# A change to a kernel

A Trainium2 kernel in raw Bass. Each change is traced through the code before it is run; then its result is given, and at the end why.

## The inputs

From the reference program:

~~~python
D_MODEL = 1024
BATCH = 1
SEQ = 512
DEPTH = 2
DEC_BATCH = 8
DEC_SEQ = 1
PAST_LEN = 1024
PAGE_SIZE = 128
N_HEADS = 16
HEAD_DIM = 64
KV_HEADS_A = 4
KV_HEADS_B = 2
G_A = N_HEADS // KV_HEADS_A
G_B = N_HEADS // KV_HEADS_B
IDX_HEADS = 8
IDX_DIM = 64
TOPK_MAX = 256
WINDOW = 128
Q_BLOCK = 128
N_BUCKETS = 32
MAX_DISTANCE = 128
D_FF = 4 * D_MODEL
ALPHA = (2 * DEPTH) ** 0.25
BETA = (8 * DEPTH) ** -0.25
N_A_LAYERS = (DEPTH + 1) // 2
N_B_LAYERS = DEPTH // 2
LN_EPS = 1e-5
NEG = -1e30
ATTN_SCALE = HEAD_DIM ** -0.5
IDX_SCALE = IDX_HEADS ** -0.5 * IDX_DIM ** -0.5
A_SIZES = [N_HEADS * HEAD_DIM, KV_HEADS_A * HEAD_DIM, KV_HEADS_A * HEAD_DIM, IDX_HEADS * IDX_DIM, IDX_DIM, IDX_HEADS]
A_IN = sum(A_SIZES)
A_SPLIT_POINTS = [int(c) for c in np.cumsum(A_SIZES)[:-1]]
B_SIZES = [N_HEADS * HEAD_DIM, KV_HEADS_B * HEAD_DIM, KV_HEADS_B * HEAD_DIM]
B_IN = sum(B_SIZES)
B_SPLIT_POINTS = [int(c) for c in np.cumsum(B_SIZES)[:-1]]
~~~

The reference program's inputs, by name, type and shape:

~~~text
x_prompt: float32 [1, 512, 1024]
x_sample: float32 [8, 1, 1024]
cache_k: float32 [1, 80, 128, 4, 64]
cache_v: float32 [1, 80, 128, 4, 64]
cache_idx_k: float32 [1, 80, 128, 64]
state_win_k: float32 [1, 8, 128, 2, 64]
state_win_v: float32 [1, 8, 128, 2, 64]
page_table: int32 [8, 8]
rel_bias_table: float32 [32, 16]
a_w_in: float32 [1, 1024, 2120]
a_w_out: float32 [1, 1024, 1024]
a_idx_ln_g: float32 [1, 64]
a_idx_ln_b: float32 [1, 64]
b_w_in: float32 [1, 1024, 1280]
b_w_out: float32 [1, 1024, 1024]
b_sink: float32 [1, 16]
ln1_g: float32 [2, 1024]
ln1_b: float32 [2, 1024]
ln2_g: float32 [2, 1024]
ln2_b: float32 [2, 1024]
mlp_w1: float32 [2, 1024, 4096]
mlp_w2: float32 [2, 4096, 1024]
~~~

## The kernel

This version passes the check below. Parts that the changes do not touch are left out, as marked.

~~~python
from contextlib import ExitStack
import math
import numpy as np
import concourse.bass as bass
from concourse import mybir
F32 = mybir.dt.float32
F32R = mybir.dt.float32r
I32 = mybir.dt.int32
ALU = mybir.AluOpType
ACT = mybir.ActivationFunctionType
AXX = mybir.AxisListType.X
P = 128
D = 1024
KT = D // P
SEQ, DB = 512, 8
TOK = SEQ + DB
TG = TOK // 2
NH, HD = 16, 64
PAST, PAGE = 1024, 128
NPG = PAST // PAGE
POOL_PAGES = 80
IDXH = 8
TOPK_P, TOPK_S = 128, 256
NB_, MAXD = 32, 128
ALPHA = (2 * 2) ** 0.25
NEG = -1e30
TAKEN = -3.0e38
EPS = 1e-5
QSCALE = HD ** -0.5
ISCALE = IDXH ** -0.5 * HD ** -0.5
QT = SEQ // P
NATW = HD + IDXH + 256
PAIRS = NH // 2
A_IN, A_OUT, MLP0, B_IN, B_OUT, MLP1, U_END = 0, 14, 22, 86, 96, 104, 168
CHUNKS = 4
SKEW = 768
# ... lines 37 to 49 stand in the diff
    return KV_PLACE[n], 16 * (NPG * len(mine) - by_sp), 16 * by_sp
def kv_before(n):
    return max([m + 1 for m in range(n) if KV_PLACE[m] == KV_PLACE[n]], default=0)
# ... lines 53 to 58 left out
        self.steps = []
# ... lines 60 to 64 left out
        self.n0 = 0
# ... lines 66 to 68 left out
def bucket(dist):
    n = np.maximum(np.asarray(dist), 0)
    exact = NB_ // 2
    nf = np.maximum(n, exact).astype(np.float32)
    large = exact + (np.log(nf / np.float32(exact)) / np.float32(math.log(MAXD / exact))
                     * np.float32(NB_ - exact)).astype(np.int32)
# ... lines 75 to 81 stand in the diff
    i, j = np.arange(P)[:, None], np.arange(P)[None, :]
    c[:, C_ID:C_ID + P] = np.eye(P)
    c[:, C_ONE:C_ONE + P] = 1.0 / D
    c[:, C_CAUS:C_CAUS + P] = np.where(j <= i, 0.0, NEG)
    dist = i + P - np.arange(2 * P)[None, :]
# ... lines 87 to 96 stand in the diff
        base = nc.sbuf_base
        usable = nc.sbuf_usable_end
        def place(name, shape, dt=F32, at=None):
            n = int(np.prod(shape[1:]))
            if at is None:
                at = words[0]
                words[0] += (n + 7) // 8 * 8
            off = (base + 31) // 32 * 32 + 4 * at
            assert off + 4 * n <= usable, (name, off + 4 * n, usable)
            return nc.alloc_sbuf_tensor_at(name, shape, dt, offset=off)
        def sem(name):
            return ctx.enter_context(nc.semaphore(name))
        UQ = place("UQ", [P, 14, TOK])
        YA = place("YA", [P, KT, TOK], at=6 * TOK)
# ... lines 111 to 113 left out
        XH = place("XH", [P, KT, TOK], F32R)
        XL = place("XL", [P, KT, TOK], F32R)
        KVR = place("KVR", [P, 3, NPG, 256], at=xw)
        BT = place("BT", [P, NH, 512], at=xw + 16640)
        KVB = place("KVB", [P, 4, NPG, 256], at=xw + 16640)
        VNEW = place("VNEW", [1, DB, 256], at=xw + 3 * 2048)
        hw = words[0]
        HH = place("HH", [P, KT, TOK], F32R)
# ... lines 122 to 127 stand in the diff
        OV = place("OV", [NH, DB, 256], at=hw + 4104 + 1032)
        KVI = place("KVI", [P, 2, NPG, 256], at=hw)
        MK = place("MK", [P, QT, 512], F32R, at=0)
        PD = place("PD", [P, 1025], at=hw + 4096)
        PDW = place("PDW", [P, P], at=hw + 7344)
        KW = place("KW", [P, DB, 129], at=hw + 6304)
        words[0] = xw + 16640 + NH * 512
# ... lines 135 to 137 left out
        rw = words[0]
        RL = place("RL", [P, TOK])
        S32 = place("S32", [P, TOK])
        PTD = place("PTD", [P, NPG, P], at=rw)
        NAT = place("NAT", [P, 5, NATW])
# ... lines 143 to 149 stand in the diff
        RS = place("RS", [P, 2, 512], at=ww + 1536)
        VW = place("VW", [P, DB, P], at=ww)
# ... lines 152 to 159 left out
        CST = place("CST", [P, C_END])
# ... lines 161 to 164 left out
        TREP = place("TREP", [NB_, P])
        LNP = place("LNP", [P, 4, 2, KT])
# ... lines 167 to 173 stand in the diff
        KST = place("KST", [P, 5, 6])
        KMV = place("KMV", [P, 5, 2])
        KSD = place("KSD", [P, 5])
        MX8 = place("MX8", [P, 8])
        MX = place("MX", [P, 3, 8])
        NMX = place("NMX", [P, 3, 8])
        SM = place("SM", [P, 3, 8])
        SKE = place("SKE", [P, 3, 8])
        DST = place("DST", [P, 4])
# ... lines 183 to 191 left out
        caus = CST[:, C_CAUS:C_CAUS + P]
        ohd = CH[:, 0:1025]
        ohw = CH[:, 1025:1025 + P]
        PS = ctx.enter_context(nc.psum_tensor("PS", [P, 8, 512], F32))
        PSF = PS[:].rearrange("p a b -> p (a b)")
# ... lines 197 to 199 left out
        cst_in = sem("cst_in")
        pt_in = sem("pt_in")
        raw_in = [sem("raw_in0"), sem("raw_in1")]
# ... lines 203 to 211 left out
        unit_done = sem("unit_done")
        ev_act, ev_dve = sem("ev_act"), sem("ev_dve")
# ... lines 214 to 218 left out
        kit_mm, kit_ev = sem("kit_mm"), sem("kit_ev")
        seq_mm, seq_ev = sem("seq_mm"), sem("seq_ev")
        is_mm, is_relu, is_acc = sem("is_mm"), sem("is_relu"), sem("is_acc")
# ... lines 222 to 229 stand in the diff
        dt_mm, dt_ev, do_mm, do_hi, do_lo = (sem("dt_mm"), sem("dt_ev"), sem("do_mm"),
                                             sem("do_hi"), sem("do_lo"))
# ... lines 232 to 265 left out
        def wait_place(eng, n):
            if n == 4:
                eng.wait_ge(ds_sum, 1)
            if n == 6:
                eng.wait_ge(unit_done, A_OUT)
            if kv_before(n):
                eng.wait_ge(kv_used, kv_before(n))
        turns_a = Turns(lambda t: (0, t + 1))
        turns_b = Turns(lambda t: (max(t - 1, 0), t + 1))
        turns_b.n0 = turns_a.N
        def quad_banks(j):
            return PS[:, j:j + 5:4, 0:TG]
        block = ctx.enter_context(nc.Block())
        @block.sync
        def _(sp):
            def load_unit(u, slot):
                sp.dma_start(WRAW[:, slot, :, :].rearrange("p k m -> p (k m)"),
                             io["wall"][bass.ds(u, 1), :, :].rearrange("o p n -> (o p) n")
                             ).then_inc(raw_in[slot], 16)
# ... lines 285 to 287 left out
            sp.dma_start(PT[:], io["pt"]).then_inc(pt_in, 16)
            for q in range(4):
                k = slice(2 * q, 2 * q + 2)
                sp.dma_start(WN[:, k, :], io["wn"][:, k, :]).then_inc(x_in[q], 16)
                sp.dma_start(X32[:, k, :], io["xT"][:, k, :]).then_inc(x_in[q], 16)
# ... lines 293 to 299 stand in the diff
            sp.wait_ge(pt_in, 16)
            with sp.Fori(4 - IDX_SP, 4) as c:
# ... lines 302 to 316 left out
            sp.wait_ge(ds_sum, 1)
# ... lines 318 to 326 left out
            sp.wait_ge(kv_used, KV_PLACE.index(3, 4) + 1)
# ... lines 328 to 340 left out
        def _(pool):
# ... lines 342 to 348 left out
            def low_part(u, slot):
                pool.wait_ge(hi_done, u + 1)
                nc.gpsimd.tensor_tensor(WLO[:, slot], WRAW[:, slot], WHI[:, slot].bitcast(F32),
                                        ALU.subtract).then_inc(lo_pool, 1)
# ... lines 353 to 393 left out
        def _(pe):
            def unit(u, slot, hi, lo, waits=None):
                for k in range(KT):
                    if waits and k in waits:
                        waits[k]()
                    for w, parts in ((WHI, (hi, lo)), (WLO, (hi,))):
                        for x in parts:
                            for g in range(2):
                                mm = pe.matmul(PS[:, 2 * slot + g, 0:TG], w[:, slot, k, :],
                                               x[:, k, TG * g:TG * g + TG],
                                               start=(k == 0 and w is WHI and x is hi),
                                               stop=(k == KT - 1 and w is WLO))
                mm.then_inc(unit_done, 1)
# ... lines 407 to 513 left out
            def prompt_attention(tn, ktile, vtile, between=None, masked=False):
                n0 = tn.n0
                def logits(i):
# ... lines 517 to 529 left out
                    for e, g, at in tn.heads_at(i):
                        r = slice(HD * e, HD * e + HD)
                        at += 1024 * (i % 2)
                        mm = pe.matmul(PSF[:, at:at + w],
# ... lines 534 to 537 left out
                def turn(i):
# ... lines 539 to 542 left out
                    for e, g, at in tn.heads_at(i):
                        for o in range(at, at + (hi - lo) * P, P):
                            mm = pe.transpose(PSF[:, 2048 + o:2048 + o + P],
                                              PB[:, i % 3, o:o + P], ident)
                    mm.then_inc(pt_mm, 1)
                def output(i):
                    t, p, pairs, lo, hi = tn.steps[i]
                    pe.wait_ge(pt_ev, n0 + i + 1)
                    if i >= 2:
                        pe.wait_ge(o_lo, n0 + i - 1)
                    w = (hi - lo) * P
                    for kb in range(hi - lo):
                        for e in range(2):
                            probs = PTB[:, i % 2, 512 * e:512 * e + pairs * w].rearrange(
                                "p (g w) -> p g w", w=w)
                            mm = pe.matmul(PS[HD * e:HD * e + HD, 6 + i % 2, 0:pairs * P],
# ... lines 559 to 561 left out
                    mm.then_inc(o_mm, 1)
# ... lines 563 to 575 left out
            for k in range(KT):
                if k % 2 == 0:
                    pe.wait_ge(x_in[k // 2], 32)
                for t in range(5):
                    m = P if t < QT else DB
                    mm = pe.matmul(PS[0:m, t, 0:NATW], X32[:, k, t * P:t * P + m], WN[:, k, :],
# ... lines 582 to 588 stand in the diff
            pe.wait_ge(nat_ev, 5)
# ... lines 590 to 595 stand in the diff
                    for t in range(QT):
                        pe.transpose(PS[:, 4, t * P:(t + 1) * P],
                                     KID[:, t, :, :].rearrange("p a d -> p (a d)"), ident)
                    pe.transpose(PS[:, 5, 0:DB], KID[0:DB, 4, :, :].rearrange("p a d -> p (a d)"),
                                 CST[0:DB, 0:DB])
                    pe.wait_ge(wd_ready, 1)
# ... lines 602 to 640 stand in the diff
                    pe.wait_ge(ev_act, i * 2 + (s - 1))
                    unit(None, s, XH, XL)
            pe.wait_ge(ev_act, A_OUT)
            pe.wait_ge(qb_ready, 1)
            pe.wait_ge(is_relu, len(items))
            for c0, c1 in spans:
                pe.matmul(PSF[:, c0:c1], TREP[:], ohd[:, c0:c1], start=True, stop=False)
# ... lines 648 to 666 stand in the diff
                             PD[:, k * P:(k + 1) * P], ident)
            pe.transpose(PS[0:1, 6, 0:P], PD[:, 1024:1025], ident).then_inc(dt_mm, 1)
            pe.wait_ge(dt_ev, 1)
            pe.wait_ge(vnew_in, 16 * DB)
            for b in range(DB):
# ... lines 672 to 675 left out
                for k in range(NPG):
                    mm = pe.matmul(o, PTD[:, k, rows], kv_place(n)[:, k, :], start=(k == 0),
                                   stop=False)
                mm.then_inc(kv_used, 1)
                pe.matmul(o, PNEW[0:1, rows], VNEW[0:1, b, :], start=False, stop=True
                          ).then_inc(ov_mm, 1)
            for b in range(DB):
                pe.wait_ge(ov_ev, b // 2 + 1)
                for gp in range(2):
                    c = (2 * b + gp) * NH
                    mm = pe.transpose(PS[:, 0, c:c + NH], OV[:, b, gp * P:(gp + 1) * P],
                                      CST[0:NH, 0:NH])
            mm.then_inc(do_mm, 1)
# ... lines 689 to 694 left out
            pe.wait_ge(o_lo, turns_a.N)
# ... lines 696 to 742 left out
        def _(act):
            def high_part(u, slot, static=True):
                if isinstance(u, int):
                    act.wait_ge(raw_in[slot], 16 * (u // 2 + 1))
                    if u >= 2:
                        act.wait_ge(unit_done, u - 1)
                nc.scalar.activation(WHI[:, slot], WRAW[:, slot], ACT.Copy).then_inc(hi_done, 1)
# ... lines 750 to 889 left out
            def prompt_attention(tn, sink, between=None):
                n0 = tn.n0
                def exps(i):
                    t, p, pairs, lo, hi = tn.steps[i]
                    act.wait_ge(smx, n0 + i + 1)
                    for j, (e, g, at) in enumerate(tn.heads_at(i)):
                        x = PB[:, i % 3, at:at + (hi - lo) * P]
                        ins = nc.scalar.activation(x, x, ACT.Exp, bias=NMX[:, i % 3, j:j + 1],
                                                   accum_out=SM[:, i % 3, j:j + 1])
                    if sink:
                        x = SKE[:, i % 3, 0:2 * pairs]
                        ins = nc.scalar.activation(x, x, ACT.Exp)
                    ins.then_inc(pexp, 1)
                def turned(i):
                    t, p, pairs, lo, hi = tn.steps[i]
                    w = pairs * (hi - lo) * P
                    act.wait_ge(pt_mm, n0 + i + 1)
                    if i >= 2:
                        act.wait_ge(o_mm, n0 + i - 1)
                    nc.scalar.activation(
                        PTB[:, i % 2, :].rearrange("p (e w) -> p e w", e=2)[:, :, 0:w],
                        PS[:, 4:6, 0:w], ACT.Copy).then_inc(pt_ev, 1)
                def out_high(i):
                    t, p, pairs, lo, hi = tn.steps[i]
                    act.wait_ge(o_mm, n0 + i + 1)
                    nc.scalar.activation(
                        XH[:, p:p + pairs, t * P:(t + 1) * P],
                        PS[:, 6 + i % 2, 0:pairs * P].rearrange("p (g q) -> p g q", q=P),
                        ACT.Copy).then_inc(o_hi, 1)
                exps(0)
                exps(1)
                if between:
                    between(-1)
                for i in range(tn.N + 1):
                    if i < tn.N:
                        turned(i)
                    if i + 2 < tn.N:
                        exps(i + 2)
                    if between:
                        between(i)
                    if i >= 1:
                        out_high(i - 1)
# ... lines 932 to 946 left out
                                 ).then_inc(seq_ev, 1)
            act.wait_ge(kstat, 1)
# ... lines 949 to 964 stand in the diff
                    nc.scalar.activation(UQ[:, u, :].rearrange("p (g t) -> p g t", g=2),
                                         banks(u % 2), ACT.Copy).then_inc(ev_act, 1)
                else:
                    nc.scalar.activation(UQ[:, u, :].rearrange("p (g t) -> p g t", g=2),
                                         banks(u % 2), ACT.Copy, scale=QSCALE
                                         ).then_inc(ev_act, 1)
                if u == 2:
                    act.wait_ge(kit_mm, 1)
                    nc.scalar.activation(KIT[:, 0:512], PS[:, 4, :], ACT.Copy
# ... lines 974 to 985 stand in the diff
                    i0 = 32 * (u - STATIC_UNITS + 4)
                    act.dma_start(bass.AP(tensor=bskew.tensor, offset=i0 * (NH * SKEW + 1),
# ... lines 988 to 990 left out
                                  ).then_inc(toe_skew, 16)
            def query_evac(i, s):
# ... lines 993 to 1004 stand in the diff
                high_part(A_OUT + s, s)
            act.wait_ge(nat_ev, 5)
            act.dma_start(io["vp"], NAT[:, 0:QT, HD + IDXH:NATW]).then_inc(outs, 16)
            act.dma_start(io["vs"], NAT[0:DB, 4, HD + IDXH:NATW]).then_inc(outs, 16)
            act.wait_ge(kid, 1)
            act.dma_start(io["kip"], KID[:, 0:QT, 0, :]).then_inc(outs, 16)
            act.dma_start(io["kis"], KID[0:DB, 4, 0, :]).then_inc(outs, 16)
# ... lines 1012 to 1018 stand in the diff
                                 ACT.Copy)
            nc.scalar.activation(PNEW[:], PS[0:1, 6, 0:P], ACT.Copy).then_inc(dt_ev, 1)
            for q in range(4):
                act.wait_ge(ov_mm, 2 * q + 2)
                nc.scalar.activation(OV[:, 2 * q:2 * q + 2, :].rearrange("p b n -> p (b n)"),
                                     PS[0:NH, 4 + q, :], ACT.Copy).then_inc(ov_ev, 1)
            act.wait_ge(do_mm, 1)
            for gp in range(2):
                for e in range(2):
                    r = slice(HD * e, HD * e + HD)
                    src = PS[r, 0, 0:2 * P].rearrange("p (b g j) -> p g j b", b=DB, g=2)
# ... lines 1030 to 1036 left out
            for j in range(4):
                act.wait_ge(unit_done, B_IN + j + 1)
                nc.scalar.activation(UQ[:, 4 + j, :].rearrange("p (g t) -> p g t", g=2),
                                     quad_banks(j), ACT.Copy,
                                     scale=QSCALE if j >= 2 else 1.0).then_inc(ev_act, 1)
            def query_units(i0, i1):
                with act.Fori(i0, i1) as i:
                    for s in range(2):
                        act.wait_ge(unit_done, i * 2 + (B_IN + s + 1))
                        nc.scalar.activation(
                            UQ[:, bass.ds(i * 2 + (4 + s), 1), :].rearrange(
                                "p o (g t) -> p (o g) t", g=2),
                            banks(s), ACT.Copy, scale=QSCALE).then_inc(ev_act, 1)
                        act.wait_ge(raw_in[s], (i + (B_IN // 2 + 2)) * 16)
# ... lines 1051 to 1061 left out
            def sample_b(i):
                if i == -1:
                    act.wait_ge(d_mx, 2)
                    nc.scalar.activation(DST[:, 3:4], SND[:], ACT.Exp, bias=DST[:, 1:2])
                    nc.scalar.activation(PDW[:], PS[:, 6, 0:P], ACT.Exp, bias=DST[:, 1:2],
                                         accum_out=DST[:, 2:3]).then_inc(d_exp, 1)
# ... lines 1068 to 1088 left out
        def _(dve):
            V = nc.vector
            count = [0]
            def after(ins):
                count[0] += 1
                ins.then_inc(own, 1)
                dve.wait_ge(own, count[0])
            def low_part(u, slot):
                if isinstance(u, int):
                    dve.wait_ge(hi_done, u + 1)
                V.tensor_tensor(WLO[:, slot], WRAW[:, slot], WHI[:, slot].bitcast(F32),
                                ALU.subtract).then_inc(lo_dve, 1)
# ... lines 1101 to 1155 left out
            def last_units(n, b, ev, residual, nxt):
# ... lines 1157 to 1163 left out
                def shift(k0, k1):
                    y = YA[:, k0:k1, :]
                    mp = MP[:].rearrange("p (o t) -> p o t", o=1).broadcast_to([P, k1 - k0, TOK])
                    if residual:
                        ins = V.scalar_tensor_tensor(out=y, in0=X32[:, k0:k1, :],
                                                     scalar=float(ALPHA), in1=mp,
                                                     op0=ALU.mult, op1=ALU.subtract)
                    else:
                        ins = V.tensor_tensor(y, y, mp, ALU.subtract)
                    ins.then_inc(pre_done, 1)
                def tile(k, pre):
                    dve.wait_ge(unit_done, b + k + 1)
                    dve.wait_ge(pre_done, 4 * n + pre)
                    ya = halves(YA[:, k, :])
                    V.tensor_tensor(ya, ya, banks(k % 2), ALU.add).then_inc(ev_dve, 1)
# ... lines 1179 to 1337 left out
            def prompt_attention(tn, sink, between=None):
                n0 = tn.n0
                def softmax_in(i):
# ... lines 1341 to 1347 left out
                    for j, (e, g, at) in enumerate(tn.heads_at(i)):
# ... lines 1349 to 1352 left out
                        ins = V.tensor_tensor_reduce(out=PB[:, i % 3, at:at + w],
# ... lines 1354 to 1356 left out
                                                     accum_out=MX[:, i % 3, j:j + 1])
# ... lines 1358 to 1378 left out
                def out_low(i):
                    t, p, pairs, lo, hi = tn.steps[i]
                    dve.wait_ge(o_hi, n0 + i + 1)
# ... lines 1382 to 1403 left out
                dve.wait_ge(x_in[q], 32)
            V.tensor_tensor(XL[:], X32[:], XH[:].bitcast(F32), ALU.subtract).then_inc(x_lo, 1)
# ... lines 1406 to 1412 stand in the diff
                            CST[0:DB, C_WD:C_WD + HD].rearrange("p (b h) -> p b h", b=DB),
                            ALU.mult).then_inc(wd_ready, 1)
# ... lines 1415 to 1433 left out
            def sample_queries():
                dve.wait_ge(kit_ev, 2)
                dve.wait_ge(idx_in, 16 * NPG * (8 - IDX_SP))
                dve.wait_ge(idx_sp, 16 * NPG * IDX_SP)
                for half in range(2):
                    r = slice(HD * half, HD * half + HD)
                    ins = V.tensor_copy(
                        IK[r, :, 1024:1025],
                        KIT[r, SEQ:TOK].rearrange("p (c s) -> p c s", s=2)[:, :, half:half + 1])
                ins.then_inc(ikn_ready, 1)
                dve.wait_ge(z_qb, 1)
                dve.wait_ge(ev_act, 4)
                qv = QB[:, 0:320].rearrange("p (c x) -> p c x", x=80)
                for half in range(2):
                    for par in range(2):
                        src = UQ[HD * par:HD * par + HD, 0:4, SEQ:TOK].rearrange(
                            "p f (c s) -> p c s f", s=2)
                        ins = V.tensor_copy(qv[HD * half:HD * half + HD, :, 8 * half + par:
                                               8 * half + par + 8:2][:, :, 0:4], src[:, :, half, :])
                ins.then_inc(qib_ready, 1)
# ... lines 1454 to 1475 stand in the diff
                if h == 0:
                    ins = V.tensor_scalar(SC[:, t - 1, 0:w], RS[:, n % 2, 0:w], wi, None, ALU.mult)
                else:
                    ins = V.scalar_tensor_tensor(out=SC[:, t - 1, 0:w], in0=RS[:, n % 2, 0:w],
# ... lines 1480 to 1483 left out
            for t in range(1, QT):
                V.tensor_scalar(SC[:, t - 1, 0:t * P], SC[:, t - 1, 0:t * P], float(ISCALE), None,
                                ALU.mult)
# ... lines 1487 to 1493 stand in the diff
            for gp in range(2):
                for e in range(2):
                    r = slice(HD * e, HD * e + HD)
                    o = gp * 136 + 4 * e
# ... lines 1498 to 1508 stand in the diff
            def sample_normalise(n, probs, sink):
                dve.wait_ge(d_exp, n)
                if sink:
                    after(V.tensor_tensor(DST[:, 2:3], DST[:, 2:3], DST[:, 3:4], ALU.add))
                after(V.reciprocal(DST[:, 2:3], DST[:, 2:3]))
# ... lines 1514 to 1525 stand in the diff
                    r = slice(HD * e, HD * e + HD)
                    src = PS[r, 0, 0:2 * P].rearrange("p (b g j) -> p g j b", b=DB, g=2)
                    m, h = slice(4 * gp, 4 * gp + 4), 8 * gp + 4 * e
# ... lines 1529 to 1542 stand in the diff
                with dve.Fori(i0, i1) as i:
                    for s in range(2):
# ... lines 1545 to 1547 left out
            dve.wait_ge(ev_act, A_OUT + 1)
# ... lines 1549 to 1552 left out
            dve.wait_ge(ev_act, A_OUT + 10)
# ... lines 1554 to 1560 left out
            dve.wait_ge(bwin, NH)
            def sample_b(i):
# ... lines 1563 to 1566 left out
                if i == 2:
                    dve.wait_ge(do_hi, 2)
                    for e in range(2):
                        r = slice(HD * e, HD * e + HD)
                        src = PS[r, 7, 0:P].rearrange("p (b j) -> p j b", b=DB)
                        ins = V.tensor_tensor(XL[r, :, SEQ:TOK], src[:, 8 * e:8 * e + 8, :],
# ... lines 1573 to 1582 left out
def kernel(**inputs):
# ... lines 1584 to 1603 left out
    parts += [w_unit_list(wb, tiles(1024, 2) + q_b),
              w_unit_list(a["b_w_out"][0][np.concatenate(q_b)], tiles(0, 8))]
# ... lines 1606 to 1611 stand in the diff
    arrays = {
        "xT": x.T.reshape(KT, P, TOK).transpose(1, 0, 2),
# ... lines 1614 to 1621 left out
        "trep": np.tile(a["rel_bias_table"], (1, DB)),
# ... lines 1623 to 1625 left out
        "snd": np.tile(a["b_sink"][0], DB).reshape(P, 1),
        "swk": a["state_win_k"][0].reshape(DB, P, P).transpose(2, 0, 1),
# ... lines 1628 to 1633 stand in the diff
                  "wksT": (P, DB, P), "wvs": (P, DB, P)}
    nc = bacc.Bacc("TRN2", target_bir_lowering=False, num_devices=1)
    io, feeds = {}, {}
    for n, v in arrays.items():
        feeds[n] = np.ascontiguousarray(v)
        io[n] = nc.dram_tensor(n, v.shape, mybir.dt.from_np(v.dtype), kind="ExternalInput").ap()
    for n, s in out_shapes.items():
        io[n] = nc.dram_tensor(n, s, F32, kind="ExternalOutput").ap()
# ... lines 1642 to 1653 left out
~~~

## The check

Each version is built for the chip and then run in the instruction-level simulator with its race detector on. The run must end, and the outputs must be finite and agree with the reference within bounds. A version can fail by a data race, a semaphore race, a deadlock, NaN or inf, wrong values, a read of memory that it has not written, or a refusal by the build. The simulator fills memory that was never written with NaN and refuses most reads of bytes that still belong to an earlier tile.

## Change 1, to the kernel above

~~~diff
--- before.py
+++ after.py
@@ -37,13 +37,13 @@
 POOL_LO = (8, 16)
 LO_SKIP = POOL_LO[1] - POOL_LO[0]
 KV_PLACE = (0, 1, 2, 3, 7, 8, 4, 5, 6, 7, 8, 4, 5, 3, 6, 7)
-EARLY_ROUNDS = 17
-TOP_STEPS = 9
-EARLY_TOP = 6
+DIGITS, STEPS = 8, 3
+STEP = (128.0 / 2048, 8.0 / 2048, 1.0 / 2048)
+SLOT_OF = (0, 1, 2, 3, 4, 5, 6, 7, 9, 10, 11)
 SP_FROM = (0, 0, 8, 8, 8, 6) + 10 * (5,)
 IDX_SP = 2
 LAST_SLOTS, FIRST_SLOTS = (2, 3, 0, 1), (4, 5, 2, 3)
-STATIC_UNITS = 10
+STATIC_UNITS = 12
 def kv_wait(n):
     mine = [m for m in range(n + 1) if KV_PLACE[m] == KV_PLACE[n]]
     by_sp = sum(NPG - SP_FROM[m] for m in mine)
@@ -75,7 +75,7 @@
     return np.where(n < exact, n, np.minimum(large, NB_ - 1))
 def one_hot(dist):
     return (np.arange(NB_)[:, None] == bucket(dist)[None, :]).astype(np.float32)
-C_ID, C_ONE, C_CAUS, C_WIN, C_WD, C_REP, C_END = 0, 128, 256, 384, 640, 704, 832
+C_ID, C_ONE, C_CAUS, C_WIN, C_WD, C_BLK, C_END = 0, 128, 256, 384, 640, 704, 832
 H_SEQ, H_DEC, H_WIN, H_END = 0, 640, 640 + 1025, 640 + 1025 + 128
 def constants():
     c = np.zeros((P, C_END), np.float32)
@@ -87,10 +87,21 @@
     c[:, C_WIN:C_WIN + 2 * P] = np.where((dist >= 0) & (dist < P), 0.0, NEG)
     for b in range(DB):
         c[b, C_WD + 8 * b:C_WD + 8 * b + 8] = 1.0
-        c[b, C_REP + NH * b:C_REP + NH * b + NH] = 1.0
+        c[NH * b + 1:NH * b + NH, C_BLK + NH * b:C_BLK + NH * b + NH] = 1.0
     h = np.concatenate([one_hot(511 - np.arange(640)), one_hot(PAST - np.arange(PAST + 1)),
                         one_hot(P - 1 - np.arange(P))], axis=1)
     return c, np.ascontiguousarray(h)
+def digit_steps():
+    h = np.tile(np.arange(NH, dtype=np.uint64), DB)
+    first = h << 28
+    first = np.where(h >= 8, first ^ 0x80000000, first ^ 0xFFFFFFFF)
+    cols = [first] + [h << (28 - 4 * r) for r in range(1, DIGITS)]
+    steps = np.zeros((P, 16), np.uint32)
+    steps[:, 0:DIGITS] = np.stack(cols, 1).astype(np.uint32)
+    steps[:, DIGITS:DIGITS + STEPS] = np.stack(
+        [(h.astype(np.float32) * np.float32(w)) for w in STEP], 1).view(np.uint32)
+    order = np.tile((PAST + 1 - np.arange(PAST + 1, dtype=np.float32)) / 2048, (P, 1))
+    return steps.view(np.float32), order.astype(np.float32)
 def program(nc, io):
     with ExitStack() as ctx:
         words = [0]
@@ -122,6 +133,7 @@
         HL = place("HL", [P, KT, TOK], F32R)
         IK = place("IK", [P, 4, 1025], at=hw)
         SR = place("SR", [HD, 1025], at=hw + 4104)
+        ORD = place("ORD", [P, 1025], at=hw + 4104)
         QB = place("QB", [P, 2176], at=hw + 4104 + 1032)
         PB = place("PB", [P, 3, 1024], at=hw)
         PTB = place("PTB", [P, 2, 1024], at=hw + 3072)
@@ -143,7 +155,8 @@
         kw = words[0]
         KID = place("KID", [P, 5, 2, HD])
         KIT = place("KIT", [P, TOK])
-        DS = place("DS", [DB, 1025])
+        DS = place("DS", [P, 1025])
+        MSK = place("MSK", [P, 1025], at=rw)
         ww = words[0]
         WN = place("WN", [P, KT, NATW])
         SC = place("SC", [P, 3, 512], at=ww)
@@ -167,7 +180,13 @@
         IGB = place("IGB", [P, 2, HD])
         SNK = place("SNK", [P, NH])
         SND = place("SND", [P, 1])
-        WB = place("WB", [HD, DB])
+        WB = place("WB", [HD, P])
+        HSB = place("HSB", [P, 16], I32, at=words[0])
+        HSF = place("HSF", [P, 16])
+        TB = place("TB", [P, 4], I32, at=words[0])
+        TF = place("TF", [P, 4])
+        CNT = place("CNT", [P, 1])
+        IND = place("IND", [P, 1])
         WD = place("WD", [DB, HD])
         PT = place("PT", [1, 64], I32)
         EPSC = place("EPSC", [P, 1])
@@ -222,8 +241,9 @@
         qib_ready, ikn_ready = sem("qib_ready"), sem("ikn_ready")
         ds_mm, ds_relu, ds_sum = sem("ds_mm"), sem("ds_relu"), sem("ds_sum")
         ds_ev = sem("ds_ev")
+        r_ind, r_dig, ord_in = sem("r_ind"), sem("r_dig"), sem("ord_in")
         wd_ready, wb_mm, wb_ev = sem("wd_ready"), sem("wb_mm"), sem("wb_ev")
-        top_p, top_s = sem("top_p"), sem("top_s")
+        top_p = sem("top_p")
         qb_ready = sem("qb_ready")
         kv_used = sem("kv_used")
         dl_mm, d_mx, d_exp, d_p = sem("dl_mm"), sem("d_mx"), sem("d_exp"), sem("d_p")
@@ -293,7 +313,7 @@
             for dst, src in ((CST[:], io["cst"]), (CH[:], io["csth"][:, 640:]),
                              (CHS[:], io["csth"][:, 0:640]), (TAB[:], io["table"]),
                              (TREP[:], io["trep"]), (LNP[:], io["lnp"]), (IGB[:], io["igb"]),
-                             (SNK[:], io["snk"]), (SND[:], io["snd"])):
+                             (SNK[:], io["snk"]), (SND[:], io["snd"]), (HSF[:], io["hst"])):
                 sp.dma_start(dst, src).then_inc(cst_in, 16)
             load_unit(0, 0)
             load_unit(1, 1)
@@ -582,7 +602,7 @@
                                    start=(k == 0), stop=(k == KT - 1))
                     if k == KT - 1:
                         mm.then_inc(nat_mm, 1)
-            pe.wait_ge(cst_in, 16 * 9)
+            pe.wait_ge(cst_in, 16 * 10)
             pe.matmul(PS[0:16, 6, 0:512], TAB[:], CHS[:, 0:512], start=True, stop=True)
             pe.matmul(PS[0:16, 7, 0:P], TAB[:], CHS[:, 512:640], start=True, stop=True
                       ).then_inc(seq_mm, 1)
@@ -590,6 +610,33 @@
             pe.wait_ge(x_lo, 1)
             items = [(t, h) for t in range(1, QT) for h in range(IDXH)]
             spans = ((0, 512), (512, 1024), (1024, 1025))
+            def index_scores():
+                pe.wait_ge(kit_ev, 2)
+                pe.wait_ge(wb_ev, 1)
+                pe.wait_ge(ev_act, 4)
+                for n, (t, h) in enumerate(items):
+                    if n >= 4:
+                        pe.wait_ge(is_relu, n - 3)
+                    r = slice(HD * (h % 2), HD * (h % 2) + HD)
+                    pe.matmul(PS[:, 4 + n % 4, 0:(t + 1) * P],
+                              UQ[r, h // 2, t * P:(t + 1) * P], KIT[r, 0:(t + 1) * P],
+                              start=True, stop=True).then_inc(is_mm, 1)
+            def sample_scores():
+                pe.wait_ge(is_relu, len(items))
+                pe.wait_ge(qib_ready, 1)
+                pe.wait_ge(ikn_ready, 1)
+                for c0, c1 in spans:
+                    for c in range(4):
+                        mm = pe.matmul(PSF[0:HD, 2048 + c0:2048 + c1],
+                                       QB[:, HD * c:HD * c + HD], IK[:, c, c0:c1],
+                                       start=(c == 0), stop=(c == 3))
+                    mm.then_inc(ds_mm, 1)
+            def digit(slot):
+                if slot in SLOT_OF:
+                    r = SLOT_OF.index(slot)
+                    pe.wait_ge(r_ind, r + 1)
+                    pe.matmul(PS[:, 7, r:r + 1], CST[:, C_BLK:C_BLK + P], IND[:],
+                              start=True, stop=True).then_inc(r_dig, 1)
             for u in range(STATIC_UNITS):
                 if u == 2:
                     pe.wait_ge(kid, 1)
@@ -602,39 +649,19 @@
                     pe.wait_ge(seq_ev, 1)
                     pe.transpose(PS[0:HD, 6, 0:DB], WD[:], CST[0:DB, 0:DB]).then_inc(kit_mm, 1)
                 if u == 5:
-                    pe.wait_ge(kit_ev, 2)
-                    pe.wait_ge(wb_ev, 1)
-                    pe.wait_ge(qib_ready, 1)
-                    pe.wait_ge(ikn_ready, 1)
-                    for c0, c1 in spans:
-                        for c in range(4):
-                            mm = pe.matmul(PSF[0:HD, 2048 + c0:2048 + c1],
-                                           QB[:, HD * c:HD * c + HD], IK[:, c, c0:c1],
-                                           start=(c == 0), stop=(c == 3))
-                        mm.then_inc(ds_mm, 1)
+                    index_scores()
+                    sample_scores()
                 if u == 6:
                     for n, (c0, c1) in enumerate(spans):
                         pe.wait_ge(ds_relu, n + 1)
-                        mm = pe.matmul(PSF[0:DB, 2048 + c0:2048 + c1], WB[:], SR[:, c0:c1],
+                        mm = pe.matmul(PSF[:, 2048 + c0:2048 + c1], WB[:], SR[:, c0:c1],
                                        start=True, stop=True)
                     mm.then_inc(ds_sum, 1)
-                if u >= STATIC_UNITS - 3:
-                    n0 = IDXH * (u - STATIC_UNITS + 3)
-                    for n in range(n0, n0 + IDXH):
-                        t, h = items[n]
-                        if n == 0:
-                            pe.wait_ge(ds_ev, 1)
-                            pe.wait_ge(ev_act, 4)
-                        if n >= 4:
-                            pe.wait_ge(is_relu, n - 3)
-                        r = slice(HD * (h % 2), HD * (h % 2) + HD)
-                        pe.matmul(PS[:, 4 + n % 4, 0:(t + 1) * P],
-                                  UQ[r, h // 2, t * P:(t + 1) * P], KIT[r, 0:(t + 1) * P],
-                                  start=True, stop=True).then_inc(is_mm, 1)
                 wait_lo(u)
                 if u >= 2:
                     pe.wait_ge(ev_act, u - 1)
-                unit(u, u % 2, XH, XL)
+                slot = 2 * (u - 6)
+                unit(u, u % 2, XH, XL, {0: lambda: digit(slot), 4: lambda: digit(slot + 1)})
             with pe.Fori(STATIC_UNITS // 2, A_OUT // 2) as i:
                 for s in range(2):
                     pe.wait_ge(lo_pool, i * 2 + (s + 1 - POOL_LO[0]))
@@ -648,19 +675,16 @@
             for b in range(DB):
                 wait_kv(b)
                 for gp in range(2):
+                    end = b == DB - 1 and gp == 1
                     q = QB[:, (2 * b + gp) * P:(2 * b + gp + 1) * P]
                     for half in range(2):
                         mm = pe.matmul(PSF[:, 512 * half:512 * half + 512], q,
                                        kv_place(b)[:, 4 * half:4 * half + 4, gp * P:(gp + 1) * P],
-                                       start=False, stop=False)
-                    pe.matmul(PSF[:, 1024:1025], q, UQ[:, 4 + gp, SEQ + b:SEQ + b + 1],
-                              start=False, stop=False)
+                                       start=False, stop=end)
+                    last = pe.matmul(PSF[:, 1024:1025], q, UQ[:, 4 + gp, SEQ + b:SEQ + b + 1],
+                                     start=False, stop=end)
                 mm.then_inc(kv_used, 1)
-            pe.wait_ge(top_s, 1)
-            for c0, c1 in spans:
-                mm = pe.matmul(PSF[:, c0:c1], CST[0:DB, C_REP:C_REP + P], DS[:, c0:c1],
-                               start=False, stop=True)
-            mm.then_inc(dl_mm, 1)
+            last.then_inc(dl_mm, 1)
             pe.wait_ge(d_p, 1)
             for k in range(NPG):
                 pe.transpose(PS[:, 4 + k // 4, (k % 4) * P:(k % 4 + 1) * P],
@@ -949,16 +973,23 @@
             nc.scalar.activation(KSD[:], KMV[:, :, 1], ACT.Sqrt, bias=EPSC[:]).then_inc(ksd, 1)
             items = [(t, h) for t in range(1, QT) for h in range(IDXH)]
             for u in range(STATIC_UNITS):
-                if u >= STATIC_UNITS - 3:
-                    n0 = IDXH * (u - STATIC_UNITS + 3)
-                    for n in range(n0, n0 + IDXH):
-                        t, h = items[n]
+                if u == 5:
+                    for n, (t, h) in enumerate(items):
                         act.wait_ge(is_mm, n + 1)
                         if n >= 2:
                             act.wait_ge(is_acc, n - 1)
                         nc.scalar.activation(RS[:, n % 2, 0:(t + 1) * P],
                                              PS[:, 4 + n % 4, 0:(t + 1) * P], ACT.Relu
                                              ).then_inc(is_relu, 1)
+                    for n, (c0, c1) in enumerate(((0, 512), (512, 1024), (1024, 1025))):
+                        act.wait_ge(ds_mm, n + 1)
+                        nc.scalar.activation(SR[:, c0:c1], PSF[0:HD, 2048 + c0:2048 + c1],
+                                             ACT.Relu).then_inc(ds_relu, 1)
+                if u == 6:
+                    act.wait_ge(ds_sum, 1)
+                    nc.scalar.activation(DS[:], PSF[:, 2048:2048 + 1025], ACT.Copy,
+                                         scale=float(ISCALE)).then_inc(ds_ev, 1)
+                    act.dma_start(ORD[:], io["ord"]).then_inc(ord_in, 16)
                 act.wait_ge(unit_done, u + 1)
                 high_part(u + 2, u % 2)
                 if u < 6:
@@ -974,12 +1005,10 @@
                                          ).then_inc(kit_ev, 1)
                     nc.scalar.activation(KIT[:, 512:520], PS[:, 5, 0:DB], ACT.Copy
                                          ).then_inc(kit_ev, 1)
-                    nc.scalar.activation(WB[:], PS[0:HD, 6, 0:DB], ACT.Copy).then_inc(wb_ev, 1)
-                if u == 4:
-                    for n, (c0, c1) in enumerate(((0, 512), (512, 1024), (1024, 1025))):
-                        act.wait_ge(ds_mm, n + 1)
-                        nc.scalar.activation(SR[:, c0:c1], PSF[0:HD, 2048 + c0:2048 + c1],
-                                             ACT.Relu).then_inc(ds_relu, 1)
+                    nc.scalar.activation(
+                        WB[:].rearrange("p (b h) -> p b h", b=DB),
+                        PS[0:HD, 6, 0:DB].rearrange("p (b o) -> p b o", o=1).broadcast_to(
+                            [HD, DB, NH]), ACT.Copy).then_inc(wb_ev, 1)
                 if u >= STATIC_UNITS - 4:
                     if u == STATIC_UNITS - 4:
                         act.wait_ge(toe_out, 16)
@@ -993,12 +1022,6 @@
                 nc.scalar.activation(
                     UQ[:, bass.ds(i * 2 + s, 1), :].rearrange("p o (g t) -> p (o g) t", g=2),
                     banks(s), ACT.Copy, scale=QSCALE).then_inc(ev_act, 1)
-            with act.Fori(STATIC_UNITS // 2, A_OUT // 2 - 1) as i:
-                for s in range(2):
-                    act.wait_ge(unit_done, i * 2 + (s + 1))
-                    act.wait_ge(raw_in[s], (i + 2) * 16)
-                    high_part(None, s)
-                    query_evac(i, s)
             for s in range(2):
                 act.wait_ge(unit_done, A_OUT - 2 + s + 1)
                 query_evac(A_OUT // 2 - 1, s)
@@ -1012,7 +1035,7 @@
             act.wait_ge(ev_act, 6)
             act.dma_start(io["kT"], UQ[:, 4:6, :]).then_inc(outs, 16)
             act.wait_ge(d_mx, 1)
-            nc.scalar.activation(PD[:], PSF[:, 0:1025], ACT.Exp, bias=DST[:, 1:2],
+            nc.scalar.activation(PD[:], PD[:], ACT.Exp, bias=DST[:, 1:2],
                                  accum_out=DST[:, 2:3]).then_inc(d_exp, 1)
             act.wait_ge(dt_mm, 1)
             nc.scalar.activation(PTD[:].rearrange("p k r -> p (k r)"), PSF[:, 2048:2048 + 1024],
@@ -1406,7 +1429,7 @@
             for u in range(2):
                 low_part(u, u)
             dve.wait_ge(nat_ev, 5)
-            dve.wait_ge(cst_in, 16 * 9)
+            dve.wait_ge(cst_in, 16 * 10)
             V.tensor_copy(IDR[:], ident).then_inc(idr_ready, 1)
             V.tensor_tensor(WD[:].rearrange("p (b h) -> p b h", b=DB),
                             NAT[0:DB, 4:5, HD:HD + IDXH].broadcast_to([DB, DB, IDXH]),
@@ -1454,22 +1477,17 @@
             items = [(t, h) for t in range(1, QT) for h in range(IDXH)]
             for u in range(2, 6):
                 low_part(u, u % 2)
-            sample_queries()
-            low_part(6, 0)
-            low_part(7, 1)
             def take_rounds(sc, rows, rounds):
                 for _ in range(rounds):
                     after(V.max(MX8[0:rows, :], sc))
                     after(V.match_replace(sc, MX8[0:rows, :], sc, TAKEN))
             def to_mask(sc, mask):
                 return V.tensor_scalar(mask, sc, -2.0e38, NEG, ALU.is_gt, ALU.mult)
-            dve.wait_ge(ds_sum, 1)
-            V.tensor_scalar(DS[:], PSF[0:DB, 2048:2048 + 1025], float(ISCALE), None, ALU.mult
-                            ).then_inc(ds_ev, 1)
-            dve.wait_ge(ds_ev, 1)
             for n, (t, h) in enumerate(items):
-                if n % IDXH == 0:
-                    take_rounds(DS[:], DB, 3)
+                if n == 8:
+                    low_part(6, 0)
+                if n == 16:
+                    sample_queries()
                 dve.wait_ge(is_relu, n + 1)
                 w = (t + 1) * P
                 wi = NAT[:, t, HD + h:HD + h + 1]
@@ -1487,7 +1505,64 @@
                 d = SC[:, t - 1, t * P:(t + 1) * P]
                 after(V.scalar_tensor_tensor(out=d, in0=d, scalar=float(ISCALE), in1=caus,
                                              op0=ALU.mult, op1=ALU.add))
-            take_rounds(DS[:], DB, EARLY_ROUNDS - 9)
+            V.tensor_copy(MK[:, 0, 0:P], caus).then_inc(top_p, 1)
+            left = [(t, i) for t in range(1, QT) for i in range(TOPK_P // 8)]
+            def prompt_rounds(count):
+                for _ in range(min(count, len(left))):
+                    t, i = left.pop(0)
+                    sc = SC[:, t - 1, 0:(t + 1) * P]
+                    take_rounds(sc, P, 1)
+                    if i == TOPK_P // 8 - 1:
+                        to_mask(sc, MK[:, t, 0:(t + 1) * P]).then_inc(top_p, 1)
+            def count_from(src, junk, r, threshold):
+                after(V.tensor_scalar(junk, src, threshold, None, ALU.is_ge, ALU.add,
+                                      accum_out=CNT[:]))
+                V.tensor_scalar(IND[:], CNT[:], TOPK_S - 0.5, None, ALU.is_ge).then_inc(r_ind, 1)
+            prompt_rounds(16)
+            prompt_rounds(4)
+            low_part(7, 1)
+            prompt_rounds(2)
+            dve.wait_ge(ds_ev, 1)
+            for r in range(DIGITS):
+                if r:
+                    after(V.tensor_tensor(TB[:, 1:2], TB[:, 0:1], HSB[:, r:r + 1], ALU.bitwise_xor))
+                count_from(DS[:], MSK[:], r, TF[:, 1:2] if r else HSF[:, 0:1])
+                prompt_rounds(1)
+                dve.wait_ge(r_dig, r + 1)
+                after(V.tensor_copy(TB[:, 2:3], PS[:, 7, r:r + 1]))
+                if r == 0:
+                    after(V.tensor_scalar(TB[:, 2:3], TB[:, 2:3], 28, None,
+                                          ALU.logical_shift_left))
+                    after(V.tensor_scalar(TB[:, 3:4], TB[:, 2:3], 31, 1, ALU.arith_shift_right,
+                                          ALU.logical_shift_right))
+                    after(V.scalar_tensor_tensor(out=TB[:, 0:1], in0=TB[:, 3:4], scalar=-1,
+                                                 in1=TB[:, 2:3], op0=ALU.bitwise_xor,
+                                                 op1=ALU.bitwise_xor))
+                else:
+                    after(V.scalar_tensor_tensor(out=TB[:, 0:1], in0=TB[:, 2:3],
+                                                 scalar=28 - 4 * r, in1=TB[:, 0:1],
+                                                 op0=ALU.logical_shift_left,
+                                                 op1=ALU.bitwise_xor))
+            dve.wait_ge(ord_in, 16)
+            after(V.scalar_tensor_tensor(out=MSK[:], in0=DS[:], scalar=TF[:, 0:1], in1=ORD[:],
+                                         op0=ALU.is_equal, op1=ALU.mult))
+            after(V.scalar_tensor_tensor(out=MSK[:], in0=DS[:], scalar=TF[:, 0:1], in1=MSK[:],
+                                         op0=ALU.is_gt, op1=ALU.add))
+            for i in range(STEPS):
+                r = DIGITS + i
+                if i:
+                    after(V.tensor_tensor(TF[:, 1:2], TF[:, 0:1], HSF[:, r:r + 1], ALU.add))
+                count_from(MSK[:], DS[:], r, TF[:, 1:2] if i else HSF[:, r:r + 1])
+                prompt_rounds(1)
+                dve.wait_ge(r_dig, r + 1)
+                if i:
+                    after(V.scalar_tensor_tensor(out=TF[:, 0:1], in0=PS[:, 7, r:r + 1],
+                                                 scalar=STEP[i], in1=TF[:, 0:1], op0=ALU.mult,
+                                                 op1=ALU.add))
+                else:
+                    after(V.tensor_scalar(TF[:, 0:1], PS[:, 7, r:r + 1], STEP[0], None, ALU.mult))
+            after(V.tensor_scalar(MSK[:], MSK[:], TF[:, 0:1], NEG, ALU.is_lt, ALU.mult))
+            prompt_rounds(5)
             dve.wait_ge(ev_act, A_OUT)
             dve.wait_ge(z_qb, 2)
             qv = QB[:].rearrange("p (b x) -> p b x", x=272)
@@ -1498,11 +1573,15 @@
                     src = UQ[r, 6 + 4 * gp:10 + 4 * gp, SEQ:TOK].rearrange("p j b -> p b j")
                     ins = V.tensor_copy(qv[r, :, o:o + 4], src)
             ins.then_inc(qb_ready, 1)
-            take_rounds(DS[:], DB, TOPK_S // 8 - EARLY_ROUNDS)
-            to_mask(DS[:], DS[:]).then_inc(top_s, 1)
+            prompt_rounds(len(left))
             def sample_max(n, logits, sink):
                 dve.wait_ge(dl_mm, n)
-                after(V.tensor_reduce(DST[:, 0:1], logits, AXX, ALU.max))
+                if n == 1:
+                    after(V.tensor_tensor_reduce(out=PD[:], in0=logits, in1=MSK[:], scale=1.0,
+                                                 scalar=TAKEN, op0=ALU.add, op1=ALU.max,
+                                                 accum_out=DST[:, 0:1]))
+                else:
+                    after(V.tensor_reduce(DST[:, 0:1], logits, AXX, ALU.max))
                 if sink:
                     after(V.tensor_tensor(DST[:, 0:1], DST[:, 0:1], SND[:], ALU.max))
                 V.tensor_scalar(DST[:, 1:2], DST[:, 0:1], -1.0, None, ALU.mult).then_inc(d_mx, 1)
@@ -1514,12 +1593,6 @@
                 V.tensor_scalar(probs, probs, DST[:, 2:3], None, ALU.mult).then_inc(d_p, 1)
             sample_max(1, PSF[:, 0:1025], False)
             sample_normalise(1, PD[:], False)
-            V.tensor_copy(MK[:, 0, 0:P], caus).then_inc(top_p, 1)
-            for t in range(1, QT - 1):
-                sc = SC[:, t - 1, 0:(t + 1) * P]
-                take_rounds(sc, P, TOPK_P // 8)
-                to_mask(sc, MK[:, t, 0:(t + 1) * P]).then_inc(top_p, 1)
-            take_rounds(SC[:, QT - 2, :], P, EARLY_TOP)
             dve.wait_ge(do_hi, 1)
             for gp in range(2):
                 for e in range(2):
@@ -1529,14 +1602,7 @@
                     ins = V.tensor_tensor(XL[r, m, SEQ:TOK], src[:, gp, h:h + 4, :],
                                           XH[r, m, SEQ:TOK].bitcast(F32), ALU.subtract)
             ins.then_inc(do_lo, 1)
-            def last_top(i):
-                sc = SC[:, QT - 2, :]
-                rounds = TOPK_P // 8 - EARLY_TOP
-                if 0 <= i < TOP_STEPS:
-                    take_rounds(sc, P, (i + 1) * rounds // TOP_STEPS - i * rounds // TOP_STEPS)
-                if i == TOP_STEPS - 1:
-                    to_mask(sc, MK[:, QT - 1, :]).then_inc(top_p, 1)
-            prompt_attention(turns_a, False, last_top)
+            prompt_attention(turns_a, False)
             last_units(0, A_OUT, 0, True, MLP0)
             mlp(1, MLP0, 8, B_IN)
             def low_parts(i0, i1):
@@ -1606,6 +1672,7 @@
     parts += mlp_units(1) + [np.zeros((2, P, D), np.float32)]
     x = np.concatenate([a["x_prompt"][0], a["x_sample"][:, 0]], axis=0)
     cst, csth = constants()
+    hst, order = digit_steps()
     ck = a["cache_k"][0].reshape(POOL_PAGES, PAGE, 2, P).transpose(0, 3, 2, 1)
     lnp = np.stack([np.stack([a[n][l].reshape(KT, P).T for n in (f"ln{i}_g", f"ln{i}_b")], 1)
                     for l in range(2) for i in (1, 2)], 1)
@@ -1628,6 +1695,8 @@
         "swv": a["state_win_v"][0].reshape(DB, P, P),
         "cst": cst,
         "csth": csth,
+        "hst": hst,
+        "ord": order,
     }
     out_shapes = {"yT": (P, KT, TOK), "kT": (P, 2, TOK), "vp": (P, QT, 256), "vs": (DB, 256),
                   "kip": (P, QT, HD), "kis": (DB, HD), "wkT": (P, P), "wv": (P, P),
~~~

### Trace

1. The diff in order.
   - Constants: EARLY_* go; DIGITS=8, STEPS=3, SLOT_OF and STEP come; STATIC_UNITS goes 10 to 12.
   - C_REP becomes C_BLK. `digit_steps` builds `hst` and `ord`.
   - SBUF: ORD at hw+4104, DS over P partitions, MSK at rw, WB [HD,P], HSB/HSF, TB/TF, CNT, IND.
   - Semaphores: r_ind, r_dig and ord_in are added, top_s is dropped, and cst_in goes from 9 to 10 DMAs.
   - PE: index scores move to u=5, ahead of the sample scores, the replicated sum is at u=6, and digit matmuls go to bank 7. The mask matmul is removed and dl_mm moves.
   - ACT: relus at u=5, DS evacuation and the ORD DMA at u=6, broadcast WB, the Fori removed, in-place exp on PD.
   - DVE: prompt rounds are interleaved with a radix search, MSK is added in `tensor_tensor_reduce`, and the later top-k blocks are removed.

2. Does the unit count close with the ACT Fori gone? The old loop would now be `Fori(6, 6)`, which is empty. Static u=11 calls `high_part(13, 1)`, and the two tail trips evacuate units 12 and 13. The PE loop is `Fori(6, 7)`; at i=6, s=0 it waits lo_pool 6*2+1-8=5, which is units 8 to 12. This closes.

3. Index scores at PE u=5 wait kit_ev 2, wb_ev 1 and ev_act 4. ACT has finished iterations 0 to 4, so ev_act is 5. For n=0..3 banks 4 to 7 are free: the transposes in 4 to 6 are covered by kit_ev and wb_ev, and the seq results by `seq_ev`. At n=4 PE waits is_relu 1, and at n=23 is_relu 20. ACT waits is_acc n-1 for RS. DVE at n=8 runs `low_part(6, 0)`, needing hi_done 7, which ACT made at u=4. At n=16 `sample_queries` needs ev_act 4 and kit_ev 2, both met, and index loads. Could raw unit 6 be stuck behind SP's ds_sum wait? The old ACT also ran `high_part(6)` at u=4 before its SR relus, so raw 6 already had to precede ds_sum. No cycle.

4. Sample scores wait is_relu 24, so banks 4 to 6 have been read. ACT relus into SR, PE multiplies by WB, and ds_sum follows. WB column 16b+h holds the weights of sample b, so all 16 rows of a sample get one dot product. ACT copies DS after ds_sum and then loads ORD over SR, whose PE reads ds_sum has ended. IK ends at hw+4100 and KVI at hw+4096; ORD occupies hw+4104 to 5129 and QB starts at 5136. No overlap.

5. Digits and progress. For u=6, slot 0 is called at k=0 and slot 1 at k=4; for u=9, slot 7 is the eighth digit; slot 8 is skipped; u=10 gives slot 9 and u=11 gives 10 and 11. That is r=0..10, eleven increments each way. `lambda: digit(slot)` is called inside `unit` before slot changes. Slots for u below 6 are negative, hence absent. PE at unit 6 waits r_ind 1; DVE needs `low_part(7, 1)`, hence hi_done 8, which ACT makes at u=5 after unit_done 6, then ds_ev, which needs only ds_sum issued before unit 6. From there DVE waits only r_dig and ord_in, whose DMA is issued before ACT's wait for unit 7. No cycle is visible.

6. Bank 7: PE writes column r after r_ind r+1, and DVE reads it after r_dig r+1, before the next IND. The Trainium skill's PSUM page names same-bank overlap of PE and VectorE as a collision; this handshake separates them. Units use banks 0 to 3. IND is rewritten only after r_dig shows its read is over.

7. Arithmetic. C_BLK sums rows 1 to 15 of a sample, giving the largest digit h still meeting 256. For r=0, h=8..15 gives positive floats 0x00000000 to 0x70000000, and h=1..7 gives 0xEFFFFFFF to 0x8FFFFFFF. h=0 gives 0xFFFFFFFF, a NaN in HSF. Does it spread? It is only a comparison scalar: `is_ge` gives 0 or 1, and row h=0 has zero weight in C_BLK. It is an input value, not an output, though a strict check of operands would see it. Digit 11: 0xB0000000, sign fill shifted to 0x7FFFFFFF, xor -1 gives 0x80000000, xor gives 0x30000000, as required. Digit 3: 0xFFFFFFFF xor 0x30000000 = 0xCFFFFFFF, also right. Later digits xor at 28-4r, down to 0. The Trainium skill's DVE operand page says bitwise ops and shifts keep raw 32 bits, and digits come over as exact small integers. Whether the builder encodes 28 and -1 as integers is not printed.

8. Ties: MSK is 1 above T, (1025-j)/2048 at T, 0 below. Steps of 128, 8 and 1 reach any multiple, so the threshold keeps exactly 256, lower index first. Final `is_lt` times NEG gives 0 for selected entries.

9. Same-engine dependencies: CNT, TB, TF and MSK writes are wrapped in `after`, and IND's reader is PE. SC scaling touches 0:t*P and the diagonal update t*P onward, then `after` waits. Prompt rounds: 16+4+2+8+3+5=38, leaving 10 of 48, all drained.

10. Does the early MK write destroy live UQ? MK ends at word 2048, inside UQ units 0 to 3 (2080). PE's index reads ended by is_relu 24, and `sample_queries` read earlier on DVE. K units 4 and 5 lie above. Safe.

11. Sample logits: TREP starts banks 0 to 2, everything accumulates, and only b=7, gp=1 stops. `last` is the final matmul, and PE completes in order. DVE adds one PSUM and one SBUF operand into PD (hw+4096 to 5121), overlapping finished IK, SR and ORD. ACT exponentiates PD after d_mx 1. PTD overwrites MSK only after d_p and dt_mm. Logit row 16b+h matches the mask row.

12. MSK needs 1025 words in RL+S32, 1040. Whether another early user sits there is in left-out placements. New permanent storage is about 160 words; the total cannot be formed. Both printed cst_in waits become 160.

13. Forecast: no fault follows from the printed lines. The riskiest new access is the bank 7 digit read, closed by `dve.wait_ge(r_dig, r + 1)` and PE's wait on r_ind. What remains is the NaN threshold, integer immediates, and the unseen neighbours of MSK. A pass is the most likely result.

Verdict before the run: it passes the check (chance of passing: 72 in 100).

### Result

The version produced NaN or inf.

~~~text
NonfiniteError: hst has 8 nan elements, 0.390625%
~~~

## Trying a fix

Step 7 of the trace found this: the pattern 0xFFFFFFFF for h=0 is a NaN. It occurs once in each of the DB = 8 samples, and 8 of the 128 x 16 elements of `hst` is the reported 0.390625%. The repair needs a finite bottom threshold there.

~~~diff
--- before.py
+++ after.py
@@ -96,4 +96,5 @@
     first = h << 28
     first = np.where(h >= 8, first ^ 0x80000000, first ^ 0xFFFFFFFF)
+    first[h == 0] = 0xFF7FFFFF
     cols = [first] + [h << (28 - 4 * r) for r in range(1, DIGITS)]
     steps = np.zeros((P, 16), np.uint32)
~~~

The eight entries become the most negative finite float. Rows h=0 have zero weight in C_BLK, so no digit changes. The other first thresholds, 0x8FFFFFFF to 0xEFFFFFFF and 0x00000000 to 0x70000000, are finite, and so are the later columns. The patch adds no space and no semaphore count. The input error came before any result of the search, so the integer immediates and the neighbours of MSK remain untested risks. Chance of passing: 77 in 100.

The patched version read memory that it had not written, or went out of bounds.

~~~text
RuntimeError: Attempt to read data for sbuf tensor HSB_107 (id: 64) accessed memory that's potentially conflicting with
  - HSF_108 (line 118, 
~~~

### A second try, on top of the first

The first fault is gone: the NaN error on `hst` no longer appears, and a second one that it hid now shows. The message, cut after "line 118,", names a read of tensor HSB whose bytes conflict with HSF. The change places `HSB` at `words[0]` and then `HSF` at those words. SP's DMA writes `HSF[:]`, so the bytes belong to HSF; at r=1 DVE reads `HSB[:, r:r+1]` for `bitwise_xor`. Placement gives the two names one address but not one tensor. TB and TF repeat the slip: the xor writes `TB[:, 1:2]`, and the count reads `TF[:, 1:2]`. Each pair must be one tensor seen under two dtypes. `bitcast` supplies that, as `WHI[:, slot].bitcast(F32)` already does; copying between separate tensors would need added instructions and could convert the bits.

~~~diff
--- before.py
+++ after.py
@@ -183,8 +183,8 @@
         SND = place("SND", [P, 1])
         WB = place("WB", [HD, P])
-        HSB = place("HSB", [P, 16], I32, at=words[0])
         HSF = place("HSF", [P, 16])
-        TB = place("TB", [P, 4], I32, at=words[0])
+        HSB = HSF[:].bitcast(I32)
         TF = place("TF", [P, 4])
+        TB = TF[:].bitcast(I32)
         CNT = place("CNT", [P, 1])
         IND = place("IND", [P, 1])
~~~

HSB and TB become integer views of HSF and TF, so each read finds bytes written through its own tensor. Addresses, space and semaphore counts stay as they were, and slices of the views work like slices of the rearranged patterns in use. The stop at HSB suggests that the r=0 shifts already ran. Left open are the later xors, the tie steps, the left-out neighbours of MSK and the final values, so a pass is likely but not certain. Chance of passing: 73 in 100.

The patched version passed the check.

The run confirms that the second refusal ends once HSB and TB are views of HSF and TF, with the first patch still in place; the patched version was not run on a chip. This hunk keeps the addresses, bytes and instructions, so it only quiets the check, by naming the owner of the bytes correctly. It gives up nothing of the change. The TB/TF half was not tested alone, and the pass does not prove it was needed.

## Why change 1 failed

Two rules decide the case. The first comes from the first message: a NaN that the kernel loads as float32 from a float32 input array fails the run, wherever its value would go. The printed lines before the change pass no integer bit patterns as float32; the printed `constants()` fills its masks with 0.0 and the finite `NEG`.

The second comes from the check's description: most reads of bytes that still belong to another tensor are refused. The printed lines before the change reread a tensor under another dtype through `bitcast`, as with `WHI`, not through a second placement.

Neither repair changes a selected digit, provided that the old comparison with the NaN gave a finite indicator: `c[NH * b + 1:NH * b + NH, ...] = 1.0` leaves the h=0 row a weight of zero. On that condition a chip would likely be unharmed by the NaN, which only feeds comparisons. The two placements shared one address and each pair had 4-byte elements, so a chip would likely read the intended bits there too.

The trace in hindsight. Step 7 reached the first fault: "h=0 gives 0xFFFFFFFF, a NaN in HSF". It then set it aside as "an input value, not an output, though a strict check of operands would see it". The check section lists "NaN or inf" as a failure without limiting it to outputs, and this NaN is in the array before any instruction runs, on every schedule. The printed `digit_steps` and `"hst": hst` in `arrays` were enough to rank it first. Step 13 listed it among leftovers and still forecast a pass.

That `is_ge` on the NaN "gives 0 or 1" was assumed in step 7 and not run. The zero weight in C_BLK protects the digit only while the h=0 indicator is finite, and it says nothing about the check.

The trace missed the second fault. Step 1 listed "HSB/HSF, TB/TF" among the placements, but no step asked which tensor owned the shared words. The printed `at=words[0]` lines, the DMA into `HSF[:]` and the reads of `HSB[:, r:r+1]`, set against the check's rule on ownership, were enough to find it.

The integer immediates that step 7 left open, and the neighbours of MSK from steps 12 and 13, stand unchanged in the patched version, which passed.

To carry over. When a change passes integer bit patterns to a kernel in a float32 array and loads them as float32, decode every pattern, the first and last digit above all, and treat an all-ones exponent as a failure even where its row is later weighted by zero. Then check that the integer and the float name are views of one tensor, not two tensors placed at one address.
